# A change to a kernel

A Trainium2 kernel in raw Bass. Each change is traced through the code before it is run; then its result is given, and at the end why.

## The inputs

From the reference program:

~~~python
D_MODEL = 1024
BATCH = 1
SEQ = 512
DEPTH = 2
GRID_W = 64
CTX_LEN = 256
N_EVEN = (DEPTH + 1) // 2
N_ODD = DEPTH // 2
EPS = 1e-6
ROPE_THETA = 10000.0
CONV_K = 5
Q_BLOCK = 128
DN_HEADS = 8
DN_DK = 128
DN_DV = 128
DN_CHUNK = 64
SSD_HEADS = 16
SSD_HEAD_DIM = 64
SSD_GROUPS = 2
SSD_STATE = 128
SSD_CHUNK = 128
SSD_INNER = SSD_HEADS * SSD_HEAD_DIM
DA_HEADS = 8
DA_DIM = 64
MLA_HEADS = 8
MLA_Q_RANK = 512
MLA_KV_RANK = 256
MLA_NOPE = 128
MLA_ROPE = 64
MLA_V = 128
FFN_HIDDEN = ((8 * D_MODEL + 3 * 256 - 1) // (3 * 256)) * 256
DN_QK = DN_HEADS * DN_DK
DN_VW = DN_HEADS * DN_DV
SSD_BC = SSD_GROUPS * SSD_STATE
EV_CONV = 2 * DN_QK + DN_VW + SSD_INNER + 2 * SSD_BC
EV_GATE = DN_VW + SSD_INNER
EV_SMALL = 4 * DN_HEADS + 2 * SSD_HEADS
EV_IN = EV_CONV + EV_GATE + EV_SMALL
EV_CONV_SPLITS = [DN_QK, 2 * DN_QK, 2 * DN_QK + DN_VW, 2 * DN_QK + DN_VW + SSD_INNER, 2 * DN_QK + DN_VW + SSD_INNER + SSD_BC]
EV_MIX = DN_VW + SSD_INNER
DA_QK = DA_HEADS * 2 * DA_DIM
~~~

The reference program's inputs, by name, type and shape:

~~~text
x: float32 [1, 512, 1024]
c: float32 [1, 1024]
ctx: float32 [1, 256, 1024]
c_ctx: float32 [1024]
ada_w: float32 [2, 1024, 6144]
ada_b: float32 [2, 6144]
norm_mix: float32 [2, 1024]
norm_ffn: float32 [2, 1024]
ffn_w_in: float32 [2, 1024, 5632]
ffn_w_out: float32 [2, 2816, 1024]
ev_w_in: float32 [1, 1024, 6720]
ev_conv_w: float32 [1, 5, 4608]
ev_conv_b: float32 [1, 4608]
dn_a_log: float32 [1, 2, 8]
dn_dt_bias: float32 [1, 2, 8]
dn_norm: float32 [1, 128]
ssd_a_log: float32 [1, 2, 16]
ssd_dt_bias: float32 [1, 2, 16]
ssd_d: float32 [1, 16]
ssd_norm: float32 [1, 1024]
ev_w_out: float32 [1, 2048, 1024]
od_w_in: float32 [1, 1024, 3904]
da_q_norm: float32 [1, 64]
da_k_norm: float32 [1, 64]
da_lambda: float32 [1, 4, 64]
da_sub_norm: float32 [1, 128]
mla_q_a_norm: float32 [1, 512]
mla_w_uq: float32 [1, 512, 1536]
mla_kv_a_norm: float32 [1, 256]
mla_w_ukv: float32 [1, 256, 2048]
mla_q_norm: float32 [1, 192]
mla_k_norm: float32 [1, 192]
od_w_out: float32 [1, 2048, 1024]
~~~

## The kernel

This version passes the check below. Parts that the changes do not touch are left out, as marked.

~~~python
import math
from contextlib import ExitStack
import numpy as np
import concourse.bass as bass
from concourse import mybir
P = 128
D = 1024
KD = D // P
LAT = 512
CTX = 256
T = LAT + CTX
HALF = T // 2
# ... lines 13 to 101 left out
    table, slab, use, chunk = {}, 0, 0, 0
# ... lines 103 to 127 left out
SQUARED0 = {r: sum(len(SQUARED[x]) for x in range(1, r)) for r in (1, 2, 3)}
ADDED = {r: [(k, parts) for k, parts in SQUARED[r] if 0 < k < KD - 1] for r in (1, 2, 3)}
ADDED0 = {r: sum(len(ADDED[x]) for x in range(1, r)) for r in (1, 2, 3)}
SPLIT0 = {r: sum(KD - WHOLE[x] for x in range(1, r)) for r in (1, 2, 3)}
# ... lines 132 to 183 left out
def slabs(a):
    S = schedule()
    out = np.zeros((sum(KV_SLABS if name == "ukv1" else n for name, (_, n, _, _) in S.items()), P, 2048), np.float32)
# ... lines 187 to 198 left out
    for layer in range(2):
        fi, fo = by_row(a["ffn_w_in"][layer]).reshape(P, KD, 2, HIDDEN), by_row(a["ffn_w_out"][layer])
        for g, n in enumerate(GROUPS[layer]):
            c0 = sum(GROUPS[layer][:g])
# ... lines 203 to 218 left out
def ada_blocks(w):
# ... lines 220 to 224 left out
    rows = np.asarray(w).transpose(0, 2, 1).reshape(48, 2, P, D).transpose(0, 2, 1, 3)
    out = out.reshape(48, P, 2048)
    out[ADA_FIRST:] = rows[ADA_FIRST:].reshape(48 - ADA_FIRST, P, 2048)
    return out
def build(nc, a, out, scr):
# ... lines 230 to 235 left out
    def sig(name):
        name = SHARED[name][0] if name in SHARED else name
        if name not in table:
            table[name] = whole.enter_context(nc.semaphore(name))
        return table[name]
# ... lines 241 to 244 left out
    with whole:
# ... lines 246 to 263 left out
        ps = whole.enter_context(nc.psum_tensor("ps", [P, 8, 512], f32))
# ... lines 265 to 325 left out
            att = tile(st, "att", [16, LAT])
            Ah, Al = tile(st, "Ah", [16, LAT], f32r), tile(st, "Al", [16, LAT], f32r)
            asq = [tile(st, f"asq{j}", [LAT]) for j in range(2)]
            ars = [tile(st, f"ars{j}", [LAT]) for j in range(2)]
        gemm.close()
        with ExitStack() as st:
            TTs = tile(st, "TTs", [NT, 2, 4, P])
            vtok, ktok = tile(st, "vtok", [NT, 512]), tile(st, "ktok", [NT, 512])
            ATs = tile(st, "ATs", [NT, 2, 4, P])
            dv = tile(st, "dv", [4, T])
            Sall = tile(st, "Sall", [2, 4, P])
            Sst = [Sall[:, d, :, :] for d in range(2)]
            with ExitStack() as s2:
                rr = [tile(s2, f"rr{d}", [4, P]) for d in range(2)]
                vn = [tile(s2, f"vn{d}", [4, P]) for d in range(2)]
                vs = [tile(s2, f"vs{d}", [4, P]) for d in range(2)]
                to = [tile(s2, f"to{d}", [4, P]) for d in range(2)]
            KE = tile(st, "KE", [NT, 4, P])
            KEsys = tile(st, "KEsys", [BS, BS])
            bpad, bsys = tile(st, "bpad", [2, BS]), tile(st, "bsys", [2, BS])
            bsc = tile(st, "bsc", [2, BS])
            ksm, krc, kcol, qcol = (tile(st, n, [BS]) for n in ("ksm", "krc", "kcol", "qcol"))
            osum, orst = tile(st, "osum", [NT, 4]), tile(st, "orst", [NT, 4])
            dq, dk = (tile(st, f"d{n}", [4, T]) for n in "qk")
            dgg = {j: tile(st, f"dgg{j}", [2, NT, 4]) for j in (0, 2, 3, 4)}
            with ExitStack() as s3:
                rhs = [tile(s3, f"rhs{j}", [4, P]) for j in range(8)]
            with ExitStack() as s3:
                Vall = tile(s3, "Vall", [2, BS, BS])
                Wall, WT0c = tile(s3, "Wall", [BS, BS]), tile(s3, "WT0c", [BS, BS])
            with ExitStack() as s3:
                X5 = [tile(s3, f"X5{j}", [4, BS]) for j in range(NT)]
                X6 = [tile(s3, f"X6{j}", [4, 64]) for j in range(2)]
            with ExitStack() as s3:
                zbuf = tile(s3, "zbuf", [4, T])
                xjunk = tile(s3, "xjunk", [2, 4, P])
            KEc = Sall[:, :, :, :].rearrange("p d h n -> p (d h n)").rearrange("p (i s) -> p i s", s=BS)
            Bs = [banks(2 * d, 2, BS * BS).rearrange("p (i n) -> p i n", i=BS) for d in range(2)]
            Wc, WTc = (Wall[:, :, :], KEc), (WT0c[:, :, :], KEsys[:, :, :])
            dsq = TTs[:, 0:3, :, :, :].rearrange("p c d h n -> p (c d h n)").rearrange("p (h t) -> p h t", h=4)
            dout = ktok[:, :, :].rearrange("p c n -> p (c n)").rearrange("p (h t) -> p h t", h=4)
            oacc = dv[:, :, :].rearrange("p h t -> p (h t)").rearrange("p (c h n) -> p c h n", c=NT, h=4)
            R6 = dv[:, :, :].rearrange("p h t -> p (h t)")[:, 0:24 * 64].rearrange("p (s n) -> p s n", n=64)
        def place(name, kb, shape, dt=f32):
            with ExitStack() as st:
                if kb:
                    tile(st, f"{name}_at", [int(256 * kb)])
                return tile(st, name, shape, dt)
        xtok, Btok = place("xtok", 48, [2, NT, 512]), place("Btok", 8, [2, NT, P])
        GM = [place(f"GM{j}", 80 + 4 * j, [8, P]) for j in range(3)]
        sz, szl = ([place(f"{n}{g}", 104 + 12 * g, [4, T], dt) for g in range(2)] for n, dt in (("sz", f32), ("szl", f32r)))
        srhs = [place(f"srhs{j}", 16 * (j // 4) + 2 * (j % 4), [2, 4, 64]) for j in range(8)]
        within_mask, within_sums = place("within_mask", 154, [64]), place("within_sums", 154.25, [64])
        halves_of = place("halves_of", 154.5, [NT, 2, 16])
        hst = [[place(f"hst{g}{d}", 36 + 4 * g + 2 * d, [512]) for d in range(2)] for g in range(2)]
        sxs = [[place(f"sxs{g}{d}", 24 + 4 * g + 2 * d, [512]) for d in range(2)] for g in range(2)]
        ssq = [place(f"ssq{j}", 140 + 2 * j, [4, P]) for j in range(2)]
        srsb = place("srs", 144, [2, P])
        srs = [srsb[:, j, :] for j in range(2)]
        ecs = [place(f"ecs{j}", 44 + 2 * j, [512]) for j in range(2)]
        cbd = place("cbd", 14, [P + NT * 32])
        cbf, dte = cbd[:, 0:P], cbd[:, P:P + NT * 32].rearrange("p (t n) -> p t n", t=NT)
        grows, heads_of = place("grows", 32, [T], f32r), place("heads_of", 72, [32 * 64], f32r)
        MhL, MhC = place("MhL", 32, [16, LAT], f32r), place("MhC", 80, [16, CTX], f32r)
        MlL, MlC = place("MlL", 64, [8, LAT], f32r), place("MlC", 96, [8, CTX], f32r)
        G0h, G0l = place("G0h", 80, [4, T], f32r), place("G0l", 92, [4, T], f32r)
        Tb = [tuple(place(f"T{n}{j}", 104 + 12 * j + 6 * x, [4, HALF], f32r) for x, n in enumerate("hl")) for j in range(3)]
        sg, hd, adl = place("sg", 140, [T]), place("hd", 143, [T]), place("adl", 146, [2, D])
        first_sum, gate_sum, up_sum = place("first_sum", 154, [HALF])[:, :], gone[:, 0:HALF], gone[:, HALF:T]
        junk = place("junk", 140, [D])[:, :]
        weight_sums = {1: place("sum1", 30, [512])[:, :], 3: place("sum3", 14, [512])[:, :], 6: gone[:, T:T + 512]}
        spare = [place(f"spare{j}", kb, [2, HALF])[:, :, :] for j, kb in enumerate((86, 89, 98, 101))]
        sx = [xT[:, 4 * g:4 * g + 4, :] for g in range(2)]
        sflat = raws[:, :, :].rearrange("p a n -> p (a n)")
        gz = [place(f"gz{j}", 146.5 + 3 * j, [T]) for j in range(2)]
        sB, sC = ([sflat[:, 2048 * x + g * T:2048 * x + (g + 1) * T] for g in range(2)] for x in range(2))
# ... lines 402 to 407 stand in the diff
        uql = place("uql", 116.5, [T], f32r)
        ones_r, blk_r = place("ones_r", 154, [P], f32r), place("blk_r", 154.5, [P], f32r)
        prb = [place(f"prb{j}", 120 + 6 * j, [2, T]) for j in range(3)]
        pT = [place(f"pT{j}", 109 + 2 * j, [4, P]) for j in range(4)]
        stats = place("stat", 155, [24])
        stat = [stats[:, 8 * j:8 * j + 8] for j in range(3)]
        def phase_begin(eng, k):
            for e in ("pe", "act", "dve", "pool"):
                eng.wait_ge(sig(f"{e}_phase"), k)
        def phase_end(eng, name, n=1):
            eng.drain().then_inc(sig(f"{name}_phase"), n)
        def loop(eng, n, body, first=0):
            if n - 1 > first:
                with eng.Fori(first, n - 1) as i:
                    body(i, False)
            body(n - 1, True)
        class Link:
            def __init__(self, eng, name, start=0):
                self.eng, self.sem, self.n = eng, sig(name), start
            def __call__(self, ins):
                self.n = self.n + 1
                ins.then_inc(self.sem, 1)
                self.eng.wait_ge(self.sem, self.n)
        def wide(t, k=KD, w=256):
            return t[:, 0:k * w].rearrange("p (k n) -> p k n", k=k)
        def load_slab(sp, n, i):
            w = width(n, i)
            sp.wait_ge(sig("slab_lo"), 2 * i + n + 1)
            for x in range(2):
                h = slice(x * w // 2, (x + 1) * w // 2)
                src = a["slabs"][n + 2 * i, :, h] if type(i) is int else \
                    a["slabs"][ds(2 * i + n, 1), :, h].rearrange("a p n -> p (a n)")
                sp.dma_start(raw[n % 2][:, h], src).then_inc(sig(f"slab_in{n % 2}"), 16)
        def width(n, i):
            n = n + 2 * i if type(i) is int else n
            if n == S["lat1"][0] + 3 or S["uq1"][0] <= n < S["out1"][0]:
                return 1024
            for l in (0, 1):
                for g, m in enumerate(GROUPS[l]):
                    if S[f"fo{l}{g}"][0] <= n < S[f"fo{l}{g}"][0] + 4:
                        return 256 * m
            return 2048
        def hi_slab(act, n, i, before=None):
            w = width(n, i)
            act.wait_ge(sig(f"slab_in{n % 2}"), 32 * i + 32 * (n // 2 + 1))
            if before is not None:
                act.wait_ge(sig("gemm_done"), before)
            nc.scalar.activation(Wh[n % 2][:, 0:w], raw[n % 2][:, 0:w], ACT.Copy).then_inc(sig("slab_hi"), 1)
        def lo_slab(pool, n, i):
            w = width(n, i)
            pool.wait_ge(sig("slab_hi"), 2 * i + n + 1)
            nc.gpsimd.tensor_tensor(Wl[n % 2][:, 0:w], raw[n % 2][:, 0:w], Wh[n % 2][:, 0:w].bitcast(f32),
                                    ALU.subtract).then_inc(sig("slab_lo"), 1)
        scr_p = scr["chunks"].rearrange("m p t -> p m t")
        vscr = scr["values"]
        mix_p = scr["mix"].rearrange("m p t -> p m t")
        def product(pe, pair, use, lhs, rhs, k, w, m=P, order=None, ready=None, cols=None, done="gemm_done", span=None):
            if use is not None:
                pe.wait_ge(sig(f"gemm_evac{pair}"), use + 1)
            for s, c in enumerate(order or range(k)):
                if span and not span[0] <= s < span[1]:
                    continue
                if ready:
                    ready(s)
                for b, at, t0, t1 in cols or (EVEN if w == T else ((0, 0, 0, w),)):
                    o = ps[0:m, 2 * pair + b, at:at + t1 - t0]
                    nc.tensor.matmul(o, lhs(c)[0], rhs(c, t0, t1)[0], start=(s == 0), stop=False)
                    nc.tensor.matmul(o, lhs(c)[0], rhs(c, t0, t1)[1], start=False, stop=False)
                    last = nc.tensor.matmul(o, lhs(c)[1], rhs(c, t0, t1)[0], start=False, stop=(s == k - 1))
            return last.then_inc(sig(done), 1) if done else last
        def normed_low(eng, r, x, k):
            eng.wait_ge(sig("nq_ld"), 16 * (r - 1) + 8 * x + k + 1)
        def slab_ready(pe, n, i):
            pe.wait_ge(sig("slab_lo"), 2 * i + n + 3)
        def pe_wide(pe, name, k, hh, hl, w, ready=None, r=None):
# ... lines 483 to 580 left out
        def pe_fo_split(pe):
            n0, ns, u0, c0 = S["fo05"]
            first, n = sum(GROUPS[0][:5]), GROUPS[0][5]
# ... lines 584 to 716 left out
        def block32(x):
            return slice(BS * x, BS * x + BS)
# ... lines 719 to 756 left out
        def z_store(sp, u):
            sp.wait_ge(sig("gz_out"), past("gz_out") + u + 1)
            sp.dma_start(scr["chunks"][48 + u], gz[u % 2][:, :]).then_inc(sig(f"store{u % 2}"), 16)
        def pe_deltanet(pe, g):
            for q, c in enumerate(INTRA):
                tc = slice(c * P, (c + 1) * P)
# ... lines 763 to 780 left out
            for q, c in enumerate(INTRA):
                tc = slice(c * P, (c + 1) * P)
# ... lines 783 to 831 left out
            def far(q, c):
# ... lines 833 to 835 left out
                for h in range(4):
                    for d in range(2):
                        near, away = slice(64 * d, 64 * d + 64), slice(64 - 64 * d, 128 - 64 * d)
# ... lines 839 to 841 left out
            def corner(q, c):
# ... lines 843 to 846 left out
                for h in range(4):
                    for d in range(2):
                        near, away = slice(64 * d, 64 * d + 64), slice(64 - 64 * d, 128 - 64 * d)
# ... lines 850 to 879 left out
            for k in range(NT):
                cs = [ORDER[d][k] for d in range(2)]
                if k:
                    for bank, src, name in ((0, dk, "rec_ks"), (2, dq, "rec_qs")):
                        for d in range(2):
                            tc = slice(cs[d] * P, (cs[d] + 1) * P)
                            pe.wait_ge(sig("rec_s"), 10 * g + 2 * (k - 1) + d + 1)
                            if k > 1 and bank == 2:
                                pe.wait_ge(sig("rec_t"), 10 * g + 2 * (k - 2) + d + 1)
                            for h in range(4):
                                ins = nc.tensor.matmul(ps[:, bank + d, h * P:(h + 1) * P], src[:, h, tc], Sst[d][:, h, :],
# ... lines 891 to 956 left out
        def pe_ssd(pe):
            def turned(n):
                g, c = SITEMS[n]
                tc = slice(c * P, (c + 1) * P)
# ... lines 961 to 964 left out
                done = sum(len(x) for slot, x in SFIN.items() if slot + 1 < n - 2)
# ... lines 966 to 975 left out
            def exponents(n, f):
# ... lines 977 to 980 left out
                early, late = slice(0, 64), slice(64, P)
# ... lines 982 to 995 left out
            def within(n):
# ... lines 997 to 1001 left out
                for h in range(8):
                    half = slice(64 * (h % 2), 64 * (h % 2) + 64)
# ... lines 1004 to 1006 left out
            def read(slot, d):
# ... lines 1008 to 1011 left out
                tc = slice(c * P, (c + 1) * P)
                n = READS.index((g, k, d))
                pe.wait_ge(sig("ss_s"), past("ss_s") + UPDATES.index((g, k - 1, d)) + 1)
                if n:
                    name, count = read_free(slot, d)
                    pe.wait_ge(sig(name), count)
# ... lines 1018 to 1020 left out
            def spread(slot, d):
# ... lines 1022 to 1025 left out
                tc = slice(c * P, (c + 1) * P)
# ... lines 1027 to 1092 left out
        for first, n, w, span, gain, r in ((0, 8, LAT, 64, V_DAQ, 0), (8, 8, T, 64, V_DAK, 1), (36, 1, T, 64, V_MKR, 3),
                                           (16, 8, LAT, P, V_MQN, None), (24, 4, LAT, 64, V_MQR, 2), (28, 8, T, P, V_MKN, None)):
            for m in range(n):
                UNITS.append((first + m, w, span, gain, r, sum(x[4] is not None for x in UNITS)))
        QKV = []
        for name in ("qk1", "lat1", "dv1", "uq1", "ukv1"):
            for i in range(S[name][1]):
                for cc in range(1 if (name, i) == ("lat1", 3) else 2):
                    up = name == "ukv1"
                    m = i if up else 2 * i + cc
                    kind = "rows" if name == "dv1" or up and cc else "latent" if name == "lat1" and m < 6 else "unit"
                    QKV.append((name, S[name][0] + (i // 2 if up else i), cc, kind, m if kind != "unit" else sum(x[3] == "unit" for x in QKV),
                                S[name][2] + i, S[name][3] + 2 * i + cc))
        SQUARES = [x for x in QKV if x[3] != "rows"]
        STORED = [x for x in QKV if x[3] != "latent"]
        ROOTS = [x for x in QKV if x[3] == "unit" or x[3] == "latent" and x[4] in (3, 5)]
        def chunk_width(x):
            return UNITS[x[4]][1] if x[3] == "unit" else T if x[3] == "rows" or x[4] >= 4 else LAT
# ... lines 1111 to 1128 left out
        def pe_chunk(pe, x):
            name, n, cc, kind, m, use, chunk = x
            k, cols = {"uq1": 4, "ukv1": 2}.get(name, KD), P if (kind, m) == ("unit", 16) else 256
            at = 512 if kind == "rows" and name == "ukv1" else 0
            lw, ll = wide(Wh[n % 2][:, at:], k, cols), wide(Wl[n % 2][:, at:], k, cols)
            half = (chunk - S[name][3]) // 2 % 2 if name == "ukv1" else cc
            def tokens(c, t0, t1):
                if k == KD:
                    return Hh[:, c, t0:t1], Hl[:, c, t0:t1]
                c = c if k == 4 else c + 4
                return latent(Lh, c)[:, t0:t1], latent(Ll, c)[:, t0:t1]
            if begins_slab(x):
                slab_ready(pe, n, 0)
            def arrived(s):
                normed_low(pe, 2, 0, s)
                if s == 4:
                    pe_part_sum(pe, 2, 1)
            if (kind, m) == ("unit", 8):
                normed_low(pe, 2, 1, KD - 1)
            if kind != "rows":
                product(pe, cc, use, lambda c: (lw[:, c, half * P:(half + 1) * P], ll[:, c, half * P:(half + 1) * P]), tokens, k, chunk_width(x),
                        ready=arrived if chunk == S["qk1"][3] else None)
                return
            pe.wait_ge(sig(f"gemm_evac{cc}"), use + 1)
            for r in range(3):
                t = (3 * half + r) * P
                o = ps[:, 2 * pair_of(x) + r // 2, (r % 2) * 256:(r % 2) * 256 + 256]
                for c in range(k):
                    h, l = tokens(c, t, t + P)
                    nc.tensor.matmul(o, h, lw[:, c, :], start=(c == 0), stop=False)
                    nc.tensor.matmul(o, h, ll[:, c, :], start=False, stop=False)
                    ins = nc.tensor.matmul(o, l, lw[:, c, :], start=False, stop=(c == k - 1))
            ins.then_inc(sig("gemm_done"), 1)
        ROUNDED = [x for x in SQUARES if x[3] == "latent" or 8 <= x[4] <= 16]
        def pe_sums(pe, x):
            name, n, cc, kind, m, use, chunk = x
            if kind == "rows":
                return
            w, e, z = chunk_width(x), STORED.index(x) if kind == "unit" else 0, SQUARES.index(x)
            span = UNITS[m][2] if kind == "unit" else P
            pe.wait_ge(sig(f"gemm_evac{cc}"), use + 2)
            first, last = (True, True) if kind == "unit" else (m in (0, 4), m in (3, 5))
            if first:
                z = sum(ROOTS.index(y) < len(ROOTS) and QKV.index(y) < QKV.index(x) for y in ROOTS)
                if z:
                    rooted_by(pe, z - 1)
            z = SQUARES.index(x)
            if x in ROUNDED:
                pe.wait_ge(sig("sq_lo"), past("sq_lo") + ROUNDED.index(x) + 2)
            for b, (t0, t1) in enumerate(((0, 512), (512, w))):
                if t1 > t0:
                    o = ps[:, 6 + b, 0:t1 - t0]
                    if x in ROUNDED:
                        mat = (ones_r if span == P else blk_r)[:, :]
                        nc.tensor.matmul(o, mat, uqh[z % 2][:, t0:t1], start=first, stop=False)
                        ins = nc.tensor.matmul(o, mat, uql[:, t0:t1], start=False, stop=last)
                    else:
                        ins = nc.tensor.matmul(o, ones if span == P else blk, usq[z % 2][:, t0:t1], start=first, stop=last)
            ins.then_inc(sig("un_ss" if kind == "unit" else "la_ss"), 1)
        def pe_qkv1(pe):
            pe.wait_ge(sig("ada_taken"), ADA_ROWED + 64)
            for q, x in enumerate(QKV[:-1]):
                name, n, cc = x[0:3]
                if name == "uq1" and x[4] == 17:
                    pe.wait_ge(sig("la_lo"), 6)
                    pe.wait_ge(sig("la_hi"), 6)
                pe_chunk(pe, x)
                if q:
                    pe_sums(pe, QKV[q - 1])
        BESIDE = ((0, 0), (1, 0), (0, 1), (1, 1), (0, 2), (3, 0), (1, 2), (3, 1), (2, 0), (2, 1), (3, 2), (2, 2))
        ITEMS = []
        for hh in range(2):
            for kind, x in (("da", 0), ("da", 1), ("ml", 0), ("da", 2), ("da", 3), ("ml", 1)):
                ITEMS.append((kind, hh, x))
        def groups_of(n):
            if ITEMS[n % 12][0] == "da":
                return [[(0, kt) for kt in range(3 * j, 3 * j + 3)] for j in range(2)]
            return [[(b, kt) for kt in (2 * j, 2 * j + 1) for b in range(2)] for j in range(3)]
        def group_first(n):
            return 28 * (n // 12) + sum(len(groups_of(m)) for m in range(n % 12))
        def pe_attention(pe):
# ... lines 1210 to 1225 stand in the diff
                            pe.wait_ge(sig("at_beside"), shared + 1)
                        rows, q, k = slice(64 * b, 64 * b + 64), int(y == 2), int(y == 1)
                        ins = nc.tensor.matmul(ps[:, bank, c:c + t1 - t0], das[hh][rows, q, tq], dak[hh][rows, k, t0:t1],
                                               start=(y == 0 and z != 2), stop=(y == 2), skip_group_check=True)
                        if (z, y) == (0, 2):
                            ins.then_inc(sig("at_beside"), 1)
                    ins.then_inc(sig("at_s"), 1)
                    return
                for b, t0, t1, bank, c in four:
# ... lines 1235 to 1244 stand in the diff
                if j == 0:
                    pe.wait_ge(sig("at_p"), past("at_p") + 12 * i + n + 1)
                pe.wait_ge(sig("at_pt"), past("at_pt") + 28 * i + g + 1)
                for s_, (b, kt) in enumerate(groups_of(n)[j]):
                    ins = nc.tensor.transpose(ps[:, 6, s_ * P:(s_ + 1) * P], prb[n % 3][:, b, kt * P:(kt + 1) * P], ident)
                ins.then_inc(sig("at_tr"), 1)
            def output(i, n, j):
                g, groups = group_first(n) + j, groups_of(n)
                kind, hh, x = ITEMS[n % 12]
                if j == 0:
                    pe.wait_ge(sig("at_o"), past("at_o") + 12 * i + n + 1)
                pe.wait_ge(sig("at_pt"), past("at_pt") + 28 * i + g + 2)
                v_, w = (av, P) if kind == "da" else (mv, 2 * P)
                if j == 0 and x == 0:
                    pe.wait_ge(sig(f"at_in{hh}{int(kind == 'ml')}"), 16 * (i + n // 12 + 1))
                for y in range(3 if kind == "da" else 2):
                    kt = groups[j][y][1] if kind == "da" else groups[j][2 * y][1]
                    ins = nc.tensor.matmul(ps[:, 7, 0:w], v_[hh][:, kt * P:(kt + 1) * P],
                                           pT[g % 4][:, y * w // P:(y + 1) * w // P, :], start=(kt == 0), stop=(kt == NT - 1))
                if j == len(groups) - 1:
                    ins.then_inc(sig("at_pv"), 1)
            def rest(i, n):
                for j in range(1, len(groups_of(n))):
                    turned(i, n, j)
                    output(i, n, j - 1)
            def turn(i, first, last):
                for n in range(12):
                    if not (last and n == 11) and not (first and n == 0):
                        scores(i, n + 1)
                    two, one = ((i, n - x) if n >= x else (i - 1, n - x + 12) for x in (2, 1))
                    if not first or n >= 2:
                        rest(*two)
                    if not first or n >= 1:
                        turned(*one, 0)
                    if not first or n >= 2:
                        output(*two, len(groups_of(two[1])) - 1)
            pe.wait_ge(sig("gemm_evac1"), S["out1"][2])
            pe.wait_ge(sig("un_sin"), 21)
            scores(0, 0)
            pe_sums(pe, QKV[-2])
            pe.wait_ge(sig("gemm_evac0"), S["out1"][2] + 1)
            scores(0, 1)
            pe.wait_ge(sig("un_root"), 37)
            pe_chunk(pe, QKV[-1])
            phase_end(pe, "pe", 9)
            pe.wait_ge(sig("gemm_evac1"), S["out1"][2] + 1)
            turn(0, True, False)
            with pe.Fori(1, 3) as i:
                turn(i, False, False)
            turn(3, False, True)
            rest(3, 10)
            turned(3, 11, 0)
            output(3, 10, len(groups_of(10)) - 1)
            rest(3, 11)
            output(3, 11, len(groups_of(11)) - 1)
        HI_ORDER = (0, 1, 4, 2, 3, 5, 6)
        SLOT = (2, 3, 0, 1, 6, 4, 5)
        SEVEN = (0, 1, 2, 3, 0, 2, 3)
        FIRST = S["fi01"][0]
        def slab_of(x):
            return S[f"fi0{x // 4 + 1}"][0] + x % 4
        def piece(t, q):
            j = SLOT[q]
            return t[j // 4][:, 512 * (j % 4):512 * (j % 4) + 512]
        def quarter(n, q):
            half, rows = {0: (0, 0), 2: (0, 1), 4: (1, 0), 5: (1, 1)}[q]
            return wide(raw[n % 2])[:, 4 * half:4 * half + 4, P * rows:P * rows + P]
        def by_k(t):
            return t.rearrange("p (k n) -> p k n", k=4)
        def source(n, q):
            return by_k(weight_sums[q]) if q in weight_sums else quarter(n, q)
        late_sum = gone[:, 0:T].rearrange("p (k n) -> p k n", k=2)
        def token_sum(b, j):
            return late_sum if (b, j) == (1, 3) else spare[j]
        def seven_tokens(q, k):
# ... lines 1320 to 1323 left out
        def pe_seven(pe, grp):
            n0, ns, u0, c0 = S[f"fi0{grp}"]
            for s in range(ns):
                x = 4 * (grp - 1) + s
                for q, bank in enumerate(SEVEN):
# ... lines 1329 to 1342 left out
                    h, l, o = piece(Wh, q), piece(Wl, q), ps[:, bank, 0:HALF]
                    for k in range(4):
                        at = slice(P * k, P * k + P)
# ... lines 1346 to 1350 left out
        def pe_ffn(pe, layer, w):
            hh, hl = (H1h, H1l) if layer else (Hh, Hl)
            gh, gl = (Gh, Gl) if layer else (G0h, G0l)
            for grp, n in enumerate(GROUPS[layer]):
# ... lines 1355 to 1358 left out
                first = 22 * layer + sum(GROUPS[layer][:grp])
# ... lines 1360 to 1578 left out
        def act_deltanet(act, g):
# ... lines 1580 to 1650 left out
            def corner_taken(q, c):
                act.wait_ge(sig("dn_y6"), 6 * g + q + 1)
                for d in range(2):
                    near, away = slice(64 * d, 64 * d + 64), slice(64 - 64 * d, 128 - 64 * d)
# ... lines 1655 to 1944 left out
        def act_attention(act, last_chunks):
            def exps(i, n):
                kind, hh, x = ITEMS[n % 12]
# ... lines 1948 to 1950 left out
                for x in range(2):
                    ins = nc.scalar.activation(prb[n % 3][:, x, :], banks(b0, 3, 2 * T)[:, x * T:(x + 1) * T], ACT.Exp,
                                               bias=st[:, x:x + 1], scale=1.0 if kind == "da" else 192 ** -0.5,
# ... lines 1954 to 1960 left out
            def taken(i, n):
                kind, hh, x = ITEMS[n % 12]
                act.wait_ge(sig("at_pv"), past("at_pv") + 12 * i + n + 4)
                w, c = (P, x * P) if kind == "da" else (2 * P, 2 * x * P)
                nc.scalar.activation(att[:, ds(2 * i + (hh if kind == "da" else 8 + hh), 1), c:c + w], ps[:, 7:8, 0:w], ACT.Copy)\
# ... lines 1966 to 1997 left out
        def scalar_program(act):
# ... lines 1999 to 2020 left out
            for g in range(2):
                phase_begin(act, 1 + g)
                act_deltanet(act, g)
                if g:
                    for d, x in ((0, slice(0, 64)), (1, slice(64, P))):
# ... lines 2026 to 2064 left out
        def rows_stored(e):
            return sum(x[3] == "rows" for x in STORED[e % 4:e + 1:4])
# ... lines 2067 to 2069 left out
        def act_qkv1(act):
            def taken(x):
# ... lines 2072 to 2076 left out
                else:
                    e = STORED.index(x)
                    stored_free(act, e)
                    if kind == "rows":
# ... lines 2081 to 2321 left out
        def pool_ffn0(pool):
# ... lines 2323 to 2335 left out
            for c0, done, name in ((1024, past("st_hi") + 121, "st"), (0, n + 1, "slab")):
                cols = slice(c0, c0 + 1024)
# ... lines 2338 to 2450 left out
        def dve_late(dve, name, i, jj):
# ... lines 2452 to 2466 left out
            at = slice(0, 2) if per == 2 else slice(jj, jj + 1)
# ... lines 2468 to 2551 left out
        def dve_deltanet(dve, g):
# ... lines 2553 to 2584 left out
            for j in range(BS - 1):
                n = BS - 1 - j
                spans = ((slice(j + 1, BS), slice(j, j + 1), slice(0, j + 1)), (slice(0, n), slice(n, n + 1), slice(n, BS)))
                held = [ps[:, 5, 256 * d:256 * d + n * (j + 1)].rearrange("p (i n) -> p i n", n=j + 1) for d in range(2)]
                for d, (rows, pivot, cols) in enumerate(spans):
                    if j:
                        dve.wait_ge(sig("dn_sv"), sv + 4 * j + 7 + d)
                    nc.vector.tensor_tensor(held[d], Bs[d][:, rows, pivot].broadcast_to([P, n, j + 1]),
                                            V[d][:, pivot, cols].broadcast_to([P, n, j + 1]), ALU.mult).then_inc(sig("dn_sv"), 1)
                for d, (rows, pivot, cols) in enumerate(spans):
                    dve.wait_ge(sig("dn_sv"), sv + 4 * j + 9 + d)
                    nc.vector.tensor_tensor(V[d][:, rows, cols], V[d][:, rows, cols], held[d], ALU.subtract).then_inc(sig("dn_sv"), 1)
# ... lines 2597 to 2618 left out
            def bank(b):
                return ps[:, b, :].rearrange("p (h n) -> p h n", h=4)
            def gated(f):
                c = FINAL[f][0]
                dve.wait_ge(sig("dn_ot"), 6 * g + f + 1)
                nc.vector.scalar_tensor_tensor(dout[:, :, c * P:(c + 1) * P], bank(6 + f % 2), vec[:, V_DNN:V_DNN + 1],
# ... lines 2625 to 2627 left out
            for k in range(NT):
                cs = [ORDER[d][k] for d in range(2)]
                for d in range(2):
                    c = cs[d]
                    if k:
                        dve.wait_ge(sig("rec_ks"), 10 * g + 2 * (k - 1) + d + 1)
                        nc.vector.tensor_tensor(bank(d), bank(d), bc(2, d, c), ALU.mult).then_inc(sig("rec_m"), 1)
                        dve.wait_ge(sig("rec_m"), 10 * g + 2 * (k - 1) + d + 1)
                        nc.vector.tensor_tensor(rr[d][:, :, :], vtok[:, c, :].rearrange("p (h n) -> p h n", h=4), bank(d),
                                                ALU.subtract).then_inc(sig("rec_r"), 1)
                if k < NT - 1:
                    for d in range(2):
# ... lines 2640 to 2642 left out
                        nc.vector.tensor_tensor(vs[d][:, :, :], bank(4 + d), bc(3, d, cs[d]), ALU.mult).then_inc(sig("rec_vs"), 1)
                for d in range(2):
                    if k < NT - 1:
                        dve.wait_ge(sig("rec_su"), 10 * g + 2 * k + d + 1)
                        if k:
                            dve.wait_ge(sig("rec_sd"), 8 * g + 2 * (k - 1) + d + 1)
                            nc.vector.tensor_tensor(Sst[d], Sst[d], bank(6 + d), ALU.add).then_inc(sig("rec_s"), 1)
                        else:
                            nc.vector.tensor_copy(Sst[d], bank(6 + d)).then_inc(sig("rec_s"), 1)
# ... lines 2652 to 2655 left out
                for d in range(2):
                    c = cs[d]
                    dve.wait_ge(sig("rec_ob"), 12 * g + 2 * k + d + 1)
                    if k:
                        dve.wait_ge(sig("rec_t"), 10 * g + 2 * (k - 1) + d + 1)
                        if c in seen:
                            nc.vector.tensor_tensor(bank(4 + d), bank(4 + d), to[d][:, :, :], ALU.add).then_inc(sig("rec_acc"), 1)
                            dve.wait_ge(sig("rec_acc"), 6 * g + len(seen_twice) + 1)
                            seen_twice.add(c)
                            nc.vector.tensor_tensor(oacc[:, c, :, :], oacc[:, c, :, :], bank(4 + d), ALU.add).then_inc(sig("rec_o"), 1)
                        else:
                            nc.vector.tensor_tensor(oacc[:, c, :, :], to[d][:, :, :], bank(4 + d), ALU.add).then_inc(sig("rec_o"), 1)
                    else:
                        nc.vector.tensor_copy(oacc[:, c, :, :], bank(4 + d)).then_inc(sig("rec_o"), 1)
# ... lines 2670 to 2690 left out
        def dve_ssd(dve):
# ... lines 2692 to 2711 left out
            def joined(g, c, bank, name, n):
                y = ps[:, bank, :].rearrange("p (h n) -> p h n", h=4)
# ... lines 2714 to 2751 left out
            def finished(x):
                n, (g, c) = FINS.index(x), x
                tc = slice(c * P, (c + 1) * P)
# ... lines 2755 to 2762 left out
            def mixed_low(c):
# ... lines 2764 to 2766 left out
                else:
                    g = c // 4 - 2
                    dve.wait_ge(sig("ss_out"), past("ss_out") + max(n + 1 for n, x in enumerate(FINS) if x[0] == g))
                    lat, ctx, ll, lc = (t[g][:, c % 4, w] for t in (sz, szl) for w in (slice(0, LAT), slice(LAT, T)))
# ... lines 2771 to 2818 left out
        def residual(dve, use, pair, layer, part, k, w, cols=None):
# ... lines 2820 to 2961 left out
        def dve_ffn(dve, layer, w):
            gh, gl = (Gh, Gl) if layer else (G0h, G0l)
            for grp, n in enumerate(GROUPS[layer]):
                first = 22 * layer + sum(GROUPS[layer][:grp])
# ... lines 2966 to 3114 left out
        def dve_attention(dve, ended, unit_low):
            def maxima(i, n):
                kind, hh, x = ITEMS[n % 12]
# ... lines 3118 to 3120 left out
                if kind == "da":
# ... lines 3122 to 3124 left out
                done = 4 * (n // 12) + sum(ITEMS[m][0] == "ml" for m in range(n % 12)) + 1
                dve.wait_ge(sig("at_x"), past("at_x") + 4 * i + done)
                nc.vector.tensor_scalar(st[:, 0:2], st[:, 0:2], -192 ** -0.5, None, ALU.mult).then_inc(sig("at_m"), 1)
            def weights(i, n):
                kind, hh, x = ITEMS[n % 12]
# ... lines 3130 to 3138 left out
                done = sum(ITEMS[m % 12][0] == "da" for m in range(n % 12)) + 8 * (n // 12) + 1
# ... lines 3140 to 3216 left out
        def sp_stage(sp, name, start=0):
# ... lines 3218 to 3238 left out
        def sync_program(sp):
# ... lines 3240 to 3271 left out
            for g in range(2):
# ... lines 3273 to 3286 left out
                if g:
                    sp.wait_ge(sig("gz_raw"), past("gz_raw") + 8)
                    for x in range(2):
                        sp.dma_start(sx[x], scr_p[:, 4 * x + 24:4 * x + 28, :]).then_inc(sig(f"sd_in{x}"), 16)
                        for t, m in ((sB[x], 32 + x), (sC[x], 34 + x)):
                            sp.dma_start(t, scr["chunks"][m]).then_inc(sig(f"sd_in{x}"), 16)
# ... lines 3293 to 3333 left out
            for i in range(S["ukv1"][1] + 1):
                done = [x for x in STORED if (x[6] - S["ukv1"][3]) // 2 == i - 1]
                for x in done:
                    if i >= 6 and x[3] == "rows":
# ... lines 3338 to 3340 left out
                for x in done:
                    if i < 6 or x[3] != "rows":
                        store_chunk(sp, x)
                if i == 1:
                    sp.wait_ge(sig("gemm_done"), S["ukv1"][3])
                    for e in (unit_store(16), unit_store(25)):
                        stored(sp, e)
                    rope_keys(sp)
                if i == 2:
                    stored(sp, unit_store(17))
                    heads_ml_rope(sp, 0, 0)
                    heads_ml_queries(sp, 0, 0)
                if i == 3:
                    stored(sp, unit_store(29))
                    heads_ml_keys(sp, 0, 0, (0,))
                if i == 6:
                    sp.wait_ge(sig("gemm_done"), S["ukv1"][3] + 12)
                    heads_ml_keys(sp, 0, 0, (1,))
                    for name, slab in (("dv1", S["dv1"][0]), ("ukv1", S["ukv1"][0])):
                        for x in STORED:
                            if x[0] == name and x[3] == "rows" and (name == "dv1" or x[1] == slab):
                                stored(sp, STORED.index(x))
                        head_values(sp, 0, 0, int(name == "ukv1"))
            phase_begin(sp, 12)
            for j in range(4):
                sp.wait_ge(sig(f"ustore{j}"), 16 * sum(x[3] == "rows" for x in STORED[j::4]))
            for j in range(2):
                sp.wait_ge(sig(f"uh{j}"), past(f"uh{j}") + 32 * len(range(j, len(UNITS), 2)))
            heads_da_keys(sp, 0, 1)
            heads_da_queries(sp, 0, 1)
            heads_ml_rope(sp, 0, 1)
            heads_ml_queries(sp, 0, 1)
            heads_ml_keys(sp, 0, 1)
            for x in range(2):
                head_values(sp, 0, 1, x)
            for x in range(2):
                load_slab(sp, S["out1"][0] + x, 0)
            for i in range(1, 4):
                for hh in range(2):
                    sp.wait_ge(sig("at_s"), past("at_s") + 12 * i + 6 * hh - 7)
                    heads_da_keys(sp, i, hh)
                    heads_da_queries(sp, i, hh)
                    sp.wait_ge(sig("at_s"), past("at_s") + 12 * i + 6 * hh - 6)
                    heads_ml_rope(sp, i, hh)
                    heads_ml_queries(sp, i, hh)
                    heads_ml_keys(sp, i, hh)
                    sp.wait_ge(sig("at_pv"), past("at_pv") + 12 * i + 6 * hh - 3)
                    for x in range(2):
                        head_values(sp, i, hh, x)
            sp_stage(sp, "out1", 1)
            sp_ffn(sp, 1)
            u0 = S["fo12"][2]
            for k in range(KD):
                sp.wait_ge(sig(f"gemm_evac{k % 2}"), u0 + k // 2 + 2)
                sp.dma_start(out[k], xT[:, k, 0:LAT]).then_inc(sig("out_done"), 16)
            sp.wait_ge(sig("out_done"), past("out_done") + 16 * KD)
        def unit_store(m):
            return [STORED.index(x) for x in STORED if x[3:5] == ("unit", m)][0]
        def stored(sp, e):
            m = STORED[e][4]
            if STORED[e][3] == "unit":
                sp.wait_ge(sig(f"uh{m % 2}"), past(f"uh{m % 2}") + 32 * (m // 2 + 1))
            else:
                sp.wait_ge(sig(f"ustore{e % 4}"), 16 * rows_stored(e))
        def heads_da_keys(sp, i, hh):
            for part, name in enumerate(("chunks", "lows")):
                sp.dma_start(dak[hh][:, part, :].bitcast(f32), scr[name][2 * i + hh + 8, :, :]).then_inc(sig(f"da_in{hh}"), 16)
        def heads_da_queries(sp, i, hh):
            for part, name in enumerate(("chunks", "lows")):
                sp.dma_start(das[hh][:, part, :].bitcast(f32), scr[name][2 * i + hh, :, 0:LAT]).then_inc(sig(f"da_in{hh}"), 16)
        def rope_keys(sp):
            for part, name in enumerate(("chunks", "lows")):
                for half in range(2):
                    sp.dma_start((krh, krl)[part][64 * half:64 * half + 64, :].bitcast(f32), scr[name][36, 0:64, :]).then_inc(sig("kr_in"), 16)
        def heads_ml_rope(sp, i, hh):
# ... lines 3416 to 3421 stand in the diff
        def heads_ml_keys(sp, i, hh, parts=(0, 1)):
            for part in parts:
                name = ("chunks", "lows")[part]
                sp.dma_start((mkh, mkl)[part][hh][:, :].bitcast(f32), scr[name][2 * i + hh + 28, :, :]).then_inc(sig(f"ml_in{hh}"), 16)
        def head_values(sp, i, hh, x):
            sp.dma_start((av, mv)[x][hh][:, :].rearrange("p (t n) -> p t n", n=P),
                         vscr[x].rearrange("(t p) n -> p t n", p=P)[:, :, ds(256 * i + P * hh, P)]).then_inc(sig(f"at_in{hh}{x}"), 16)
        def store_chunk(sp, x):
            name, n, cc, kind, m, use, chunk = x
            e = STORED.index(x)
            if kind == "rows":
                sp.wait_ge(sig(f"gemm_evac{cc}"), use + 2)
                half = (chunk - S[name][3]) // 2 % 2 if name == "ukv1" else cc
                src = ebuf[e % 4][:, :].rearrange("p (t n) -> p t n", t=3)
                dst = vscr[int(name == "ukv1")].rearrange("(t p) n -> p t n", p=P)[:, 3 * half:3 * half + 3, 256 * (m // 2):256 * (m // 2) + 256]
            else:
                first, w = UNITS[m][0:2]
                for name, t, dst in (("un_hi", uh, "chunks"), ("un_lo", ul, "lows")):
                    sp.wait_ge(sig(name), past(name) + m + 1)
                    sp.dma_start(scr[dst][first, :, 0:w], t[m % 2][:, 0:w].bitcast(f32)).then_inc(sig(f"uh{m % 2}"), 16)
                return
            sp.dma_start(dst, src).then_inc(sig(f"ustore{e % 4}"), 16)
        block = whole.enter_context(nc.Block())
        @block.sync
        def _(sp):
            sync_program(sp)
        @block.scalar
        def _(act):
            scalar_program(act)
        @block.gpsimd
        def _(pool):
            gpsimd_program(pool)
        @block.vector
        def _(dve):
            vector_program(dve)
        @block.tensor
        def _(pe):
            tensor_program(pe)
def kernel(**inputs):
    import concourse.bacc as bacc
    from concourse.bass_utils import run_bass_kernel_spmd
    f32 = mybir.dt.float32
    host = {name: np.asarray(v) for name, v in inputs.items()}
    nc = bacc.Bacc("TRN2", target_bir_lowering=False, num_devices=1, dynamic_dma_scratch_size=8192)
    weights, gate_w = slabs(host)
    tokens = np.concatenate([host["x"][0], host["ctx"][0]], axis=0)
    packed = {"slabs": weights, "gate_w": gate_w, "ada": ada_blocks(host["ada_w"]), "small": small_vectors(host),
              "xT": np.ascontiguousarray(tokens.T).reshape(KD, P, T), "consts": constants(),
              "cond": np.broadcast_to(np.stack([host["c"][0], host["c_ctx"]]), (P, 2, D))}
    arrays, a = {}, {}
    for name, arr in packed.items():
        arrays["in_" + name] = np.ascontiguousarray(arr, np.float32)
        a[name] = nc.dram_tensor("in_" + name, arr.shape, f32, kind="ExternalInput").ap()
    out = nc.dram_tensor("out", (KD, P, LAT), f32, kind="ExternalOutput").ap()
    kw = {}
    scr = {"chunks": nc.dram_tensor("chunks", (52, P, T), f32, **kw).ap(),
           "values": nc.dram_tensor("values", (2, T, D), f32, **kw).ap(),
           "lows": nc.dram_tensor("lows", (37, P, T), f32, **kw).ap(),
           "mix": nc.dram_tensor("mix", (16, P, T), f32, **kw).ap()}
    build(nc, a, out, scr)
    r = run_bass_kernel_spmd(nc, [arrays], core_ids=[0])
    return np.ascontiguousarray(r.results[0]["out"].reshape(D, LAT).T).reshape(1, LAT, D)
~~~

## The check

Each version is built for the chip and then run in the instruction-level simulator with its race detector on. The run must end, and the outputs must be finite and agree with the reference within bounds. A version can fail by a data race, a semaphore race, a deadlock, NaN or inf, wrong values, a read of memory that it has not written, or a refusal by the build. The simulator fills memory that was never written with NaN and refuses most reads of bytes that still belong to an earlier tile.

## Change 1, to the kernel above

~~~diff
--- before.py
+++ after.py
@@ -402,6 +402,7 @@
         das, dak, mkh, mkl, mqh, mql, mrs = ([place(f"{n}{j}", at + (b0, b1)[j], shape, f32r) for j in range(2)] for n, at, b0, b1, shape in (
             ("das", 0, 64, 81, [2, LAT]), ("dak", 8, 64, 81, [2, T]), ("mkh", 0, 20, 95, [T]), ("mkl", 0, 0, 98, [T]),
             ("mqh", 0, 12, 101, [LAT]), ("mql", 0, 14, 103, [LAT]), ("mrs", 0, 6, 105, [LAT])))
+        mrt = [place(f"mrt{j}", kb, [LAT], f32r) for j, kb in enumerate((117, 85))]
         krh, krl = place("krh", 28, [T], f32r), place("krl", 68, [T], f32r)
         av, mv = [place("av0", 16, [T]), place("av1", 138, [T])], [place("mv0", 3, [T]), place("mv1", 78, [T])]
         uqh = [place(f"uqh{j}", 148 + 3 * j, [T], f32r) for j in range(2)]
@@ -1210,16 +1211,16 @@
             def scores(i, n):
                 kind, hh, x = ITEMS[n % 12]
                 if x == 0:
-                    name, count = (f"da_in{hh}", 64) if kind == "da" else (f"ml_in{hh}", 96)
+                    name, count = (f"da_in{hh}", 64) if kind == "da" else (f"ml_in{hh}", 112)
                     pe.wait_ge(sig(name), past(name) + count * (i + n // 12) + count)
                     if kind == "ml":
                         pe.wait_ge(sig("kr_in"), past("kr_in") + 64)
                 pe.wait_ge(sig("at_e"), past("at_e") + 12 * i + n + 1)
                 b0 = 3 * ((n + 1) % 2)
                 four = ((1, 0, 256, b0 + 1, 256), (0, 0, 512, b0, 0), (0, 512, T, b0 + 1, 0), (1, 256, T, b0 + 2, 0))
+                shared = 12 * i + n
                 if kind == "da":
                     tq = slice(x * P, (x + 1) * P)
-                    shared = 8 * i + sum(ITEMS[m % 12][0] == "da" for m in range(n))
                     for z, y in BESIDE:
                         b, t0, t1, bank, c = four[z]
                         if (z, y) == (2, 0):
@@ -1235,10 +1236,19 @@
                     tq = slice((2 * x + b) * P, (2 * x + b + 1) * P)
                     qh, ql, qr, kh, kl = (t[hh] for t in (mqh, mql, mrs, mkh, mkl))
                     terms = ((qh[:, tq], kh[:, t0:t1]), (qh[:, tq], kl[:, t0:t1]), (ql[:, tq], kh[:, t0:t1]),
-                             (qr[:, tq], krh[:, t0:t1]), (qr[:, tq], krl[:, t0:t1]))
+                             (qr[:, tq], krh[:, t0:t1]))
                     for y, (q, k) in enumerate(terms):
-                        ins = nc.tensor.matmul(ps[:, bank, c:c + t1 - t0], q, k, start=(y == 0 and (b, t0) != (0, 512)),
-                                               stop=(y == len(terms) - 1), skip_group_check=True)
+                        nc.tensor.matmul(ps[:, bank, c:c + t1 - t0], q, k, start=(y == 0 and (b, t0) != (0, 512)),
+                                         stop=False, skip_group_check=True)
+                for z in (1, 0, 3, 2):
+                    b, t0, t1, bank, c = four[z]
+                    rows, tq = slice(64 * b, 64 * b + 64), slice((2 * x + b) * P, (2 * x + b + 1) * P)
+                    if z == 2:
+                        pe.wait_ge(sig("at_beside"), shared + 1)
+                    ins = nc.tensor.matmul(ps[:, bank, c:c + t1 - t0], (mrs, mrt)[b][hh][rows, tq], krl[rows, t0:t1],
+                                           start=False, stop=True, skip_group_check=True)
+                    if z == 0:
+                        ins.then_inc(sig("at_beside"), 1)
                 ins.then_inc(sig("at_s"), 1)
             def turned(i, n, j):
                 g = group_first(n) + j
@@ -3416,6 +3426,8 @@
             for half, name in enumerate(("chunks", "lows")):
                 sp.dma_start(mrs[hh][64 * half:64 * half + 64, :].bitcast(f32), scr[name][24 + i, 64 * hh:64 * hh + 64, 0:LAT])\
                     .then_inc(sig(f"ml_in{hh}"), 16)
+            sp.dma_start(mrt[hh][64:P, :].bitcast(f32), scr["chunks"][24 + i, 64 * hh:64 * hh + 64, 0:LAT])\
+                .then_inc(sig(f"ml_in{hh}"), 16)
         def heads_ml_queries(sp, i, hh):
             for part, name in enumerate(("chunks", "lows")):
                 sp.dma_start((mqh, mql)[part][hh][:, :].bitcast(f32), scr[name][2 * i + hh + 16, :, 0:LAT]).then_inc(sig(f"ml_in{hh}"), 16)
~~~

### Trace

1. The diff, hunk by hunk.
 - Hunk 1: new tiles `mrt0` at 117 KB and `mrt1` at 85 KB, each `[LAT]` f32r, 2 KiB per partition.
 - Hunk 2: the `ml_in{hh}` count goes from 96 to 112. `shared` becomes `12 * i + n` for both kinds of item and sizes waits on `at_beside`.
 - Hunk 3: in the `ml` branch the full-height `krl` term leaves the loop. Four 64-row matmuls in order z = 1, 0, 3, 2 replace it on banks b0, b0+1, b0+2, with an `at_beside` increment on z = 0 and a wait before z = 2.
 - Hunk 4: one more DMA per `heads_ml_rope`, chunk `24 + i` into `mrt[hh][64:P]`, incrementing `ml_in{hh}` by 16.

2. Placement of `mrt0`: 117 to 119 KB. The printed neighbours are `pT` (109 + 2j, 2 KiB each, ending at 117), `prb` (from 120), and `uql` at 116.5 with 3 KiB, ending at 119.5. So `mrt0` lies over `uql`. Is `uql` still being read when the new DMA lands?
 `uql` is read in `pe_sums` only for `ROUNDED`: latent chunks and units 8 to 16. Units 8 to 15 are the `da` keys and 16 is the rope key, the last chunk of `lat1`. All belong to `qk1` and `lat1`, before `dv1`, `uq1` and `ukv1`.
 `pe_qkv1` runs the sums of chunk q-1 after chunk q, so the last `uql` read is queued after the first `dv1` chunk.
 `heads_ml_rope(sp, 0, 0)` is in the `i == 2` branch, and `i == 1` has already done `sp.wait_ge(sig("gemm_done"), S["ukv1"][3])`. That count needs the last `uq1` chunk, many matmuls after the `uql` reads. The Trainium skill's tensor engine page says matmuls start and complete in program order, so those reads are over. The wait on `gemm_done` closes this overlap. Earlier tenants such as `Tb[1]` (116 to 128) belong to layer 0.

3. Placement of `mrt1`: 85 to 87 KB. `das1` is 81 to 85, `dak1` is 89 to 95, `mv1` is 78 to 81. No printed attention tile is in 85 to 89. `spare0` (86 to 89) and `G0h` (80 to 92) are layer 0 FFN.
 The first write is `heads_ml_rope(sp, 0, 1)`, after `phase_begin(sp, 12)`, which waits for four engines. The places of `att`, `Ah`, `Al`, `ebuf`, `uh`, `ul` and the latents are left out, so a hidden tenant cannot be ruled out there.

4. Who writes the bytes read? For b = 0 the operand is `mrs[hh][0:64, tq]`, loaded from "chunks" (half 0), the high part. For b = 1 it is `mrt[hh][64:128, tq]`, loaded from the same "chunks" rows by the new DMA: 64 source rows to 64 partitions, 512 columns. Rows 0 to 63 of `mrt` are never written and never read. `krl` holds the 64 low rows in both halves by `rope_keys`, and `kr_in` is waited at 64 (four DMAs).
 `tq` reaches (2 * 1 + 1 + 1) * 128 = 512, in bounds. The write and read names agree.

5. The `ml_in` count. Per (i, hh): rope 3 DMAs, queries 2, keys 2, so 7 * 16 = 112. For (0, 0) the keys come as parts `(0,)` and `(1,)`, still two.
 The wait for n = 2 is 112, for n = 8 it is 112 on the other semaphore, and for i = 3 it is 448, met by four loads. The next load of a buffer is issued only after an `at_s` count that follows the earlier wait, so loads of successive trips do not mix. Whether another name inherits this semaphore through `SHARED` with a fixed `past` is left out.

6. Reuse of `mrt` across trips. For i = 1, hh = 0, `sp` waits `at_s` past + 12 + 0 - 6 = 6: items 0 to 5 done, and item 5 is the last `ml` of head half 0. For hh = 1 the wait is 12, item 11 included. At i = 3 they are 30 and 36, by the same rule.
 `at_s` is on z = 2, which does not read `mrt`. Could z = 3, issued just before on the other row tile, still be reading? The Trainium skill's tensor engine page states that concurrent matmuls end in program order and that a single increment on the last is sound. This closes it.

7. The `at_beside` count. Every item now increments once: DA on (0, 2), ML on z = 0. Item 0 of trip 0 waits for 1, item 2 (`ml`) for 3, item 11 of trip 0 for 12. `scores(i, 12)` gives `12 * i + 12`, which equals item 0 of trip i+1. The last, item 11 of trip 3, waits for 48.
 In DA, (0, 2) precedes (2, 0) in `BESIDE`; in ML, z = 0 precedes z = 2. The increment is always issued before the wait on the same engine, so no deadlock. The DA formula moved along with the extra increments, so no DA wait is met early. The old `8 * i` for four trips ended at 32; a hidden successor name with that offset would matter, but no printed one exists.

8. PSUM banks. With b0 = 0: z = 1 writes bank 0 from rows 0 to 63; z = 0 bank 1 from rows 64 to 127; z = 3 bank 2 from rows 64 to 127; z = 2 bank 1 from rows 0 to 63. The Trainium skill's PSUM page forbids two row tiles writing one bank × quadrant at once. The only pair on one bank is z = 0 and z = 2, and `pe.wait_ge(sig("at_beside"), shared + 1)` stands between them on z = 0's own completion. Pairs z = 1 with z = 0, and z = 3 with z = 2, use different banks.
 What of the full-height matmuls before? They run in order banks 1, 0, 1, 2. The last writes bank 2 and z = 1 writes bank 0. z = 3 follows on bank 2, but a 128-row matmul uses z = 3's own row groups too, so it is not a disjoint tile running beside it, and z = 0 goes first on those rows. Afterwards `turned` writes bank 6. The skill does not name the full-height case separately; this is a small open risk.

9. Accumulation flags. Term y = 0 of z = 0 clears bank b0+1, and z = 2 has no start, so it overwrites columns 0 to 255 with clear bits. z = 1 and z = 3 clear their own banks. All `krl` terms use `start=False` on columns already written, so they add, and `stop=True` ends each group. The spans 256, 512, 256, 512 fit their banks, with z = 0 at column 256.

10. Values. The old `qr` by `krl` gave high × low plus low × low. The new one gives high × low alone, and `krh` still gives high × high plus low × high. The missing term is a product of two remainders, the same size as the `ql` by `kl` term already omitted in the main part. No meaningful error.

11. Operand legality: f32r, 64 rows starting at partition 0 or 64 in both operands, as each row tile requires, with output from partition 0. DMA goes DRAM to SBUF on the sync queue with matching dtypes through `bitcast(f32)`.

12. Weighing. The riskiest new access is the `mrt0` load over `uql`, closed by the `gemm_done` wait at `i == 1`. Next is the pair of row tiles on bank b0+1, closed by the `at_beside` wait. What stays unproven is hidden tenancy at 85 to 87 KB, hidden semaphore offsets, and the full-height to row-tile adjacency. No printed line shows a fault, so the forecast is a pass.

Verdict before the run: it passes the check (chance of passing: 77 in 100).

### Result

The version passed the check. It also gave the right result on a Trainium2 chip.

## Why change 1 passed

A near version failed with a data race:

~~~text
PsumBankConflict: PSUM bank conflict (core 0): PE WRITE(ps) and the earlier PE WRITE(ps) both use PSUM bank 4, partitions 0-31, and nothing orders them: the earlier instruction is PE instruction #10052 and engine PE is only synchronized with PE instructions through #10034. PSUM collision: two Tensor Engine matmuls from different row tiles (stationary operands at SBUF partitions 64 and 0, tiling mode 64x128) write the same PSUM bank quadrant (partitions 0-127 and 0-127) without ordering. The PE array runs different row tiles of one tiling mode concurrently; on trn2 this is NRT error 1004 (PSUM_COLLISION) at 4 or more fp32 columns per matmul and silently wrong sums at 1-2 columns.
[cut]
~~~

From that version to this one:

~~~diff
--- before.py
+++ after.py
@@ -1219,7 +1219,7 @@
                 b0 = 3 * ((n + 1) % 2)
                 four = ((1, 0, 256, b0 + 1, 256), (0, 0, 512, b0, 0), (0, 512, T, b0 + 1, 0), (1, 256, T, b0 + 2, 0))
+                shared = 12 * i + n
                 if kind == "da":
                     tq = slice(x * P, (x + 1) * P)
-                    shared = 8 * i + sum(ITEMS[m % 12][0] == "da" for m in range(n))
                     for z, y in BESIDE:
                         b, t0, t1, bank, c = four[z]
@@ -1241,9 +1241,13 @@
                         nc.tensor.matmul(ps[:, bank, c:c + t1 - t0], q, k, start=(y == 0 and (b, t0) != (0, 512)),
                                          stop=False, skip_group_check=True)
-                for z in (1, 0, 2, 3):
+                for z in (1, 0, 3, 2):
                     b, t0, t1, bank, c = four[z]
                     rows, tq = slice(64 * b, 64 * b + 64), slice((2 * x + b) * P, (2 * x + b + 1) * P)
+                    if z == 2:
+                        pe.wait_ge(sig("at_beside"), shared + 1)
                     ins = nc.tensor.matmul(ps[:, bank, c:c + t1 - t0], (mrs, mrt)[b][hh][rows, tq], krl[rows, t0:t1],
                                            start=False, stop=True, skip_group_check=True)
+                    if z == 0:
+                        ins.then_inc(sig("at_beside"), 1)
                 ins.then_inc(sig("at_s"), 1)
             def turned(i, n, j):
~~~

The change splits the `krl` term into 64-row matmuls. Two of them write one bank: z = 0 from rows 64 to 127 and z = 2 from rows 0 to 63, both to `b0 + 1`. The Trainium skill's PSUM page says row tiles cannot access one bank at the same time, and that software must synchronize them. Queue order is not enough, although the columns are disjoint.

The passing version has `if z == 2: pe.wait_ge(sig("at_beside"), shared + 1)`, and z = 0 carries the increment. `shared = 12 * i + n` counts one increment per item, so the wait needs this item's own z = 0 to complete. The order `(1, 0, 3, 2)` puts z = 3, on bank `b0 + 2`, between the two.

The near version had `(1, 0, 2, 3)` and neither increment nor wait. Its message names bank 4 and stationary operands at partitions 64 and 0. Bank 4 is `b0 + 1` with `b0 = 3`, which even n gives; the first `ml` item is n = 2. The pair is therefore z = 0 and then z = 2. That the earlier instruction #10052 is item 2's z = 0 is likely, as the message does not give the item. PE's synchronization reached only #10034, before it. The same collision on a chip is not run; the message and the skill page both name `PSUM_COLLISION`.

The trace in hindsight. The forecast was right. Step 8 decided it: it found z = 0 and z = 2 as the only pair on one bank and named the `at_beside` wait. Step 7 correctly recounts that semaphore at one increment per item, ending at 48.

Step 12 ranks the `mrt0` load over `uql` first and this pair second; the near run shows what happens without the wait for the second.

Steps 3, 5 and 7 left doubts on left-out lines: tenants at 85 to 87 KB, `SHARED` and `past`. The check's pass settles these for the simulator. Step 8's doubt about a full-height matmul followed by a row tile raised no error in the check, and the chip gave the right result.

To carry over. When a matmul is split into row tiles, list the PSUM bank each piece writes; any two from different row tiles of one tiling mode on one bank and quadrant need a wait that covers the first's completion, or an explicit drain, between them, even within the Tensor Engine queue. If an existing semaphore is reused, recount every wait on it.
